# A change to a kernel

A Trainium2 kernel in raw Bass. Each change is traced through the code before it is run; then its result is given, and at the end why.

## The inputs

From the reference program:

~~~python
D_MODEL = 2048
BATCH = 1
SEQ = 256
DEPTH = 2
HEAD_DIM = 128
N_HEADS = D_MODEL // HEAD_DIM
H_DIFF = N_HEADS // 4
H_FOX = (N_HEADS - H_DIFF) // 2
H_DIL = N_HEADS - H_FOX - H_DIFF
DIFF_QK_DIM = HEAD_DIM // 2
DIFF_V_DIM = HEAD_DIM
DIL_PATTERNS = ((128, 1), (512, 4), (2048, 16))
Q_BLOCK = 128
NUM_BUCKETS = 32
MAX_DISTANCE = 2048
D_FF = 4 * D_MODEL
N_MOD = 6
RMS_EPS = 1e-6
FOX_QKV = 3 * H_FOX * HEAD_DIM
DIL_QKV = 3 * H_DIL * HEAD_DIM
DIFF_QK = 4 * H_DIFF * DIFF_QK_DIM
DIFF_V = H_DIFF * DIFF_V_DIM
P_IN = FOX_QKV + H_FOX + DIL_QKV + DIFF_QK + DIFF_V
SPLIT_IDX = [FOX_QKV, FOX_QKV + H_FOX, FOX_QKV + H_FOX + DIL_QKV, FOX_QKV + H_FOX + DIL_QKV + DIFF_QK]
kernel_name = "hybrid_fox_dilated_diff_adaln"
_drawn_inputs = setup_inputs
def setup_inputs(seed: int = 0) -> dict:
    key = jax.random.key(seed)
    ks = jax.random.split(key, 18)
    f32 = jnp.float32
    nrm = lambda k, shape, s: jax.random.normal(k, shape, f32) * s
    return {
        "x": nrm(ks[0], (BATCH, SEQ, D_MODEL), 1.0),
        "c": nrm(ks[1], (BATCH, D_MODEL), 1.0),
        "w_ada": nrm(ks[2], (DEPTH, D_MODEL, N_MOD * D_MODEL), 0.5 * D_MODEL ** -0.5),
        "b_ada": nrm(ks[3], (DEPTH, N_MOD * D_MODEL), 0.02),
        "norm1_g": 1.0 + nrm(ks[4], (DEPTH, D_MODEL), 0.05),
        "w_in": nrm(ks[5], (DEPTH, D_MODEL, P_IN), D_MODEL ** -0.5),
        "b_forget": 2.0 + nrm(ks[6], (DEPTH, H_FOX), 0.5),
        "lambda_q1": nrm(ks[7], (DEPTH, DIFF_QK_DIM), 0.1),
        "lambda_k1": nrm(ks[8], (DEPTH, DIFF_QK_DIM), 0.1),
        "lambda_q2": nrm(ks[9], (DEPTH, DIFF_QK_DIM), 0.1),
        "lambda_k2": nrm(ks[10], (DEPTH, DIFF_QK_DIM), 0.1),
        "diff_subln_g": 1.0 + nrm(ks[11], (DEPTH, DIFF_V_DIM), 0.05),
        "w_out": nrm(ks[12], (DEPTH, D_MODEL, D_MODEL), D_MODEL ** -0.5),
        "norm2_g": 1.0 + nrm(ks[13], (DEPTH, D_MODEL), 0.05),
        "w_mlp1": nrm(ks[14], (DEPTH, D_MODEL, D_FF), D_MODEL ** -0.5),
        "w_mlp2": nrm(ks[15], (DEPTH, D_FF, D_MODEL), D_FF ** -0.5),
        "rel_table": nrm(ks[16], (NUM_BUCKETS, H_DIL + H_DIFF), 0.5),
        "final_norm_g": 1.0 + nrm(ks[17], (D_MODEL,), 0.05),
    }
def setup_inputs(seed=0):
    import zlib
    import numpy as np
    out = dict(_drawn_inputs(seed))
    spreads = {}
    factors = {'lambda_q1': 3.587,
     'lambda_k1': 5.643,
     'lambda_q2': 8.0,
     'lambda_k2': 7.144,
     'diff_subln_g': 4.45}
    for name, (base, spread) in spreads.items():
        noise = np.random.default_rng([zlib.crc32(name.encode()), seed]).standard_normal(out[name].shape)
        drawn = base * np.exp(spread * noise) if base else spread * noise
        out[name] = __import__('jax').numpy.asarray(drawn.astype(out[name].dtype))
    for name, factor in factors.items():
        out[name] = (out[name] * factor).astype(out[name].dtype)
    return out
~~~

## The kernel

This version passes the check below. Parts that the changes do not touch are left out, as marked.

~~~python
from contextlib import ExitStack
import math
import numpy as np
import concourse.bass as bass
from concourse import mybir
F32 = mybir.dt.float32
F32R = mybir.dt.float32r
ALU = mybir.AluOpType
ACT = mybir.ActivationFunctionType
AX_X = mybir.AxisListType.X
P = 128
D = 2048
S = 256
DEPTH = 2
TB = S // P
KT = D // P
HD = 128
H_FOX, H_DIL, H_DIFF = 6, 6, 4
DQK = 64
# ... lines 20 to 23 left out
TOP = 3e38
NB = H_DIL + H_DIFF
NUM_BUCKETS, MAX_DISTANCE = 32, 2048
N = 512
CH = 8
RING = 4
GROUPS = 48
FF0 = 16
PART = 1024
PAIRS = 8
# ... lines 34 to 37 left out
PAIR_A, PAIR_B, PAIR_T = 0, 2, 4
NORM_BANKS = (4, 5, 2, 3, 6, 7, 4, 5)
B_T, B_Y, B_M = 4, 6, 7
# ... lines 41 to 48 stand in the diff
OUT_ORDER = ([(j, k) for j in (0, 1) for k in range(6)] + [(j, k) for j in (0, 1) for k in (6, 7)]
             + [(j, k) for j in (2, 3) for k in range(CH)])
def lam_init(layer):
# ... lines 52 to 76 left out
def trunk(nc, x, c, w_ada, b_ada, norm1_g, w_in, b_forget, lambda_q1, lambda_k1, lambda_q2, lambda_k2,
          diff_subln_g, w_out, norm2_g, w_mlp1, w_mlp2, rel_table, final_norm_g,
          hot, kinds, causal, tri, ident, flip, out):
    with ExitStack() as ctx:
# ... lines 81 to 83 left out
        def sem(name):
            return ctx.enter_context(nc.semaphore(name))
        x_res = sb("x_res", [P, TB, D])
        h_hi, h_lo = sb("h_hi", [P, KT, S], F32R), sb("h_lo", [P, KT, S], F32R)
        u_hi, u_lo = sb("u_hi", [P, KT, S], F32R), sb("u_lo", [P, KT, S], F32R)
        gate = sb("gate", [P, D])
# ... lines 90 to 93 left out
        area = sb("area", [P, 7168])
        bias = sb("bias", [P, NB, S])
        ident_sb, tri_sb = sb("ident_sb", [P, P]), sb("tri_sb", [P, P])
# ... lines 97 to 99 left out
        mods = sb("mods", [P, 2, 2, KT])
        gsc = sb("gsc", [P, KT])
# ... lines 102 to 111 left out
        ps = ctx.enter_context(nc.psum_tensor("ps", [P, 8, 512], F32))
# ... lines 113 to 115 left out
        f_row = area[:, 5376:5632]
        f_one = area[:, 4864:5376].rearrange("p (a n) -> p a n", a=2)
        pair_bias = f_one
# ... lines 119 to 125 stand in the diff
        squares = area[:, 1024:2560], area[:, 2560:3072]
        xn = area[:, 4096:6144].rearrange("p (b t n) -> p b t n", b=2, t=TB)
        h32 = area[:, 6144:7168].rearrange("p (b n) -> p b n", b=2)
# ... lines 129 to 140 left out
        w_used = sem("w_used")
# ... lines 142 to 145 left out
        mod_summed = sem("mod_summed")
        mod_out = sem("mod_out")
        out_act = sem("out_act")
        out_dve = sem("out_dve")
        gated_done = sem("gated_done")
        x_first = sem("x_first")
        sq_done = sem("sq_done")
        stat_sum, stat_ms, stat_rstd = sem("stat_sum"), sem("stat_ms"), sem("stat_rstd")
# ... lines 154 to 160 stand in the diff
        f_turned, f_tok, f_sums, f_copied, f_masked = (sem(k) for k in (
            "f_turned", "f_tok", "f_sums", "f_copied", "f_masked"))
        qk_turned, qk_copied = sem("qk_turned"), sem("qk_copied")
        scored, z_done, exp_done, rden_done, rlam_done, first_scaled, p_done = (sem(k) for k in (
            "scored", "z_done", "exp_done", "rden_done", "rlam_done", "first_scaled", "p_done"))
        p_turned, p_copied, y_done, y_hi, y_lo = (sem(k) for k in ("p_turned", "p_copied", "y_done", "y_hi", "y_lo"))
        ysq_done, yms_done, yrs_done, yn_done, yn_turned, y32_done = (sem(k) for k in (
# ... lines 168 to 174 stand in the diff
        bias_mm, dist_mm, dist_out, dist_saved, flipped_in, bias_out, lam_dot, lam_exp, lam_diff, lam_done = (sem(k) for k in (
            "bias_mm", "dist_mm", "dist_out", "dist_saved", "flipped_in", "bias_out", "lam_dot", "lam_exp", "lam_diff", "lam_done"))
        bias_taken, stood, stood_pool = sem("bias_taken"), sem("stood"), sem("stood_pool")
        y_final, s_out = sem("y_final"), sem("s_out")
        scratch = nc.dram_tensor("bias_by_distance", (NB, 383), F32).ap()
        blocks = bass.AP(tensor=scratch.tensor, offset=scratch.offset, ap=[[1, P], [383, NB], [1, S]])
        def tiles0(l):
# ... lines 182 to 190 stand in the diff
            def load_chunk(q, s, sources):
                sp.wait_ge(w_split, q + 1)
                for lo, width, src in sources:
                    sp.dma_start(w_raw[:, s, :, lo:lo + width], src).then_inc(w_landed[s], 32 // len(sources))
            def load_tile(layer, t, k, col):
                sp.wait_ge(a_done, t + 1)
                sp.dma_start(ada_raw[:, k % 4, :], w_ada[layer, k * P:(k + 1) * P, bass.ds(col, PART)])\
                  .then_inc(a_landed[k % 4], 16)
            def group(q, sources, before, tiles, loaded=0):
                for c in range(loaded, CH):
                    load_chunk(q + c, c % RING, sources(c))
                    counts, first, tile = before if c < 4 else tiles
                    at = c + 4 if c < 4 else c - 4
                    for n in range(first + sum(counts[:at]), first + sum(counts[:at + 1])):
                        tile(n)
# ... lines 206 to 246 left out
            for l in range(DEPTH):
# ... lines 248 to 251 left out
                t0 = tiles0(l)
# ... lines 253 to 266 left out
                group(chunk_no(l, 11), two(wi, COL_DIFF + 512 + S, COL_DIFF + 1024 + S), none, (TILES_11, 0, tile_c))
                tiles_c = TILES_11 + TILES_OUT
                for s, (j, k) in enumerate(OUT_ORDER):
# ... lines 270 to 290 stand in the diff
                t, j = n % TB, n // TB
                sp.wait_ge(y_final, n + 1)
                sp.dma_start(out[0, t * P:(t + 1) * P, N * j:N * j + N], x_res[:, t, N * j:N * j + N]).then_inc(s_out, 16)
            sp.wait_ge(s_out, 16 * 4 * TB)
        @block.gpsimd
        def _(pool):
            pool.sem_inc(w_split, RING)
            pool.sem_inc(w_used, RING)
# ... lines 299 to 305 left out
            def start_part(n, slot, free, layer, col):
                if free is not None:
                    pool.wait_ge(mod_summed, free)
                    pool.sem_inc(stood_pool, 1)
                pool.memset(ada_acc[:, slot, :], 0.0).then_inc(acc_zeroed, 1)
                pool.wait_ge(acc_zeroed, n + 1)
                pool.dma_start(ada_acc[0:1, slot, :], b_ada[layer:layer + 1, bass.ds(col, PART)]).then_inc(acc_bias[slot], 16)
# ... lines 313 to 319 left out
            for l in range(DEPTH):
                n0 = tiles0(l) // 16
# ... lines 322 to 327 left out
                with pool.Fori(0, 3) as i:
                    start_part(n0 + 1 + i, 1, n0 + 1 + i, l, 3 * D + PART * i)
                start_part(n0 + 4, 0, n0 + 3, l, 2 * D + PART)
                start_part(n0 + 5, 1, n0 + 4, l, 4 * D + PART)
# ... lines 332 to 345 stand in the diff
        def _(act):
            def round_chunk(q, s, turn):
                act.wait_ge(w_landed[s], 32 * turn)
                act.wait_ge(w_used, q + 1)
                act.activation(w_hi[:, s], w_raw[:, s], ACT.Copy).then_inc(w_rounded, 1)
            def group(l, g, side, take_out, last=False):
# ... lines 352 to 363 left out
            def mod_row(n, col):
                act.wait_ge(mod_summed, n + 1)
                act.activation(gate[:, bass.ds(col, N)], ps[:, B_Y, :], ACT.Copy)
                act.activation(gate[:, bass.ds(col + N, N)], ps[:, B_M, :], ACT.Copy).then_inc(mod_out, 1)
# ... lines 368 to 371 left out
            def qk_copy(pair, scale):
                act.wait_ge(qk_turned, pair + 1)
                act.activation(q_t, ps[:, B_T, :], ACT.Copy, scale=scale)
                act.activation(k_t, ps[:, B_T + 1, :], ACT.Copy).then_inc(qk_copied, 1)
            def exps(pair, maps):
                act.wait_ge(z_done, pair + 1)
                for m in range(maps):
                    for b in range(TB):
                        r = z[:, m, P * b:P + 2 * P * b]
                        last = act.activation(r, r, ACT.Exp, scale=-1.0, bias=low[:, 2 * m + b:2 * m + b + 1],
                                              accum_out=den[:, 2 * m + b:2 * m + b + 1])
                last.then_inc(exp_done, 1)
            def p_copy(pair):
                act.wait_ge(p_turned, pair + 1)
                act.activation(p_t[:, 0, :], ps[:, B_T, 0:384], ACT.Copy)
                act.activation(p_t[:, 1, :], ps[:, B_T + 1, 0:384], ACT.Copy).then_inc(p_copied, 1)
# ... lines 388 to 391 left out
            def y_squares(pair):
                act.wait_ge(y_done, pair + 1)
                for m in range(4):
                    last = act.activation(y32[:, m * P:(m + 1) * P], ps[:, B_Y, m * P:(m + 1) * P], ACT.Square,
                                          accum_out=yss[:, m:m + 1])
                last.then_inc(ysq_done, 1)
            def y_gain(l, n, k):
                act.wait_ge(yn_turned, n + 1)
                act.activation(y32, ps[:, B_M, :], ACT.Copy, scale=sub_col[:, l:l + 1]).then_inc(y32_done, 1)
                act.wait_ge(y32_done, n + 1)
                act.activation(u_hi[:, k:k + 2, :], y32.rearrange("p (a n) -> p a n", a=2), ACT.Copy).then_inc(y_hi, 1)
            def squares_ahead(n, groups):
                act.wait_ge(out_dve, groups)
                for t in range(TB):
                    if t:
                        act.wait_ge(sq_done, 4 * n + 1)
                    act.activation(squares[0], x_res[:, t, 0:3 * N], ACT.Square, accum_out=ssq[:, t, 0:1]).then_inc(sq_done, 1)
            def squares_rest(n, firsts, groups):
                for t in range(TB):
                    if t == 0:
                        act.wait_ge(x_first, firsts)
                    else:
                        act.wait_ge(out_dve, groups)
                    act.wait_ge(sq_done, 4 * n + 2 + t)
                    act.activation(squares[1], x_res[:, t, 3 * N:D], ACT.Square, accum_out=ssq[:, t, 1:2]).then_inc(sq_done, 1)
# ... lines 417 to 431 stand in the diff
            act.activation(cols[:], ps[:, B_T, 0:80], ACT.Copy).then_inc(cols_done, 1)
            act.wait_ge(lam_dot, 1)
# ... lines 434 to 445 left out
            for n in range(4):
                if n == 3:
                    for s in range(RING):
                        round_chunk(s, s, 1)
                mod_column(n, mods[:, 0, n // 2, 8 * (n % 2):8 * (n % 2) + 8])
# ... lines 451 to 458 stand in the diff
                    act.activation(wf_hi[:], wf_raw[:], ACT.Copy).then_inc(wf_rounded, 1)
                def log_forget():
# ... lines 461 to 463 left out
                    act.activation(fe, fa, ACT.Exp, scale=-1.0).then_inc(f_e, 1)
                    act.wait_ge(f_e, l + 1)
                    act.activation(fl, fe, ACT.Ln, bias=1.0).then_inc(f_l, 1)
# ... lines 467 to 474 left out
                with act.Fori(0, 3) as i:
# ... lines 476 to 478 left out
                    group(l, 3 * i + 2, mixer(2 * i + pair0, 2 * i), lambda: qkv_out(l, 3 * i + 2, 2, PAIR_B))
                    group(l, 3 * i + 3, mixer(2 * i + (pair0 + 1), 2 * i + H_FOX), lambda: qkv_out(l, 3 * i + 3, 0, PAIR_A))
                    mods2 = mods[:, 1].rearrange("p a k -> p (a k)")
# ... lines 482 to 500 stand in the diff
                    for j in range(8):
                        def squared():
                            for b in range(2):
                                u = 8 * f + (2 * (j - 1) + b)
                                act.wait_ge(relu_turned, u + 1)
                                act.wait_ge(u_split, u + 1)
                                act.activation(u32[:, b, :], ps[:, B_T + b, :], ACT.Square).then_inc(u32_done, 1)
                                act.wait_ge(u32_done, u + 1)
# ... lines 509 to 511 left out
                        def relu():
                            act.wait_ge(w_used, 8 * CH * i + (RING + chunk_no(l, FF0) + 8 * CH * first + CH * (j + 1)))
                            bank = PAIR_A if j % 2 == 0 else PAIR_B
# ... lines 515 to 538 stand in the diff
                dve.wait_ge(w_rounded, q + 1)
                dve.tensor_tensor(w_lo[:, s], w_raw[:, s], w_hi[:, s].bitcast(F32), ALU.subtract).then_inc(w_split, 1)
            def sum_tile(t, k, slot, parts):
                dve.wait_ge(a_landed[k % 4], 4 * t + 16 * (k // 4 + 1))
                if k == 0:
                    dve.wait_ge(acc_bias[slot], 16 * parts)
                dve.wait_ge(a_done, t + k + 4)
                dve.scalar_tensor_tensor(out=ada_acc[:, slot, :], in0=ada_raw[:, k % 4, :], scalar=cols[:, k:k + 1],
                                         in1=ada_acc[:, slot, :], op0=ALU.mult, op1=ALU.add).then_inc(a_done, 1)
            def group(l, g, counts, tile, side, take_out, last=False):
# ... lines 549 to 580 left out
            def diff_weights(l, pair, n):
# ... lines 582 to 592 left out
                for m in range(2):
                    for b in range(TB):
                        at = slice(P * b, P + 2 * P * b)
                        last = dve.scalar_tensor_tensor(out=z[:, m, at], in0=z[:, 2 + m, at],
# ... lines 597 to 603 left out
            def y_norm(n):
                dve.wait_ge(ysq_done, n + 1)
                dve.tensor_scalar(yms[:], yss[:], 1.0 / HD, EPS, ALU.mult, ALU.add).then_inc(yms_done, 1)
                dve.wait_ge(yrs_done, n + 1)
                for m in range(4):
                    last = dve.tensor_scalar(y32[:, m * P:(m + 1) * P], ps[:, B_Y, m * P:(m + 1) * P], yrs[:, m:m + 1],
                                             None, ALU.mult)
                last.then_inc(yn_done, 1)
            def y_split_diff(pair, k):
# ... lines 613 to 619 stand in the diff
                for t in range(TB):
# ... lines 621 to 627 stand in the diff
                dve.wait_ge(sq_done, 4 * n + 4)
                dve.tensor_tensor(ssum[:], ssq[:, :, 0], ssq[:, :, 1], ALU.add).then_inc(stat_sum, 1)
                dve.wait_ge(stat_sum, n + 1)
                dve.tensor_scalar(msq[:], ssum[:], 1.0 / D, EPS, ALU.mult, ALU.add).then_inc(stat_ms, 1)
            def scale_piece(n, s):
                if s == 0:
                    dve.wait_ge(stat_rstd, n + 1)
                if s >= 2:
                    dve.wait_ge(xt_done, 8 * n + 2 * s - 2)
                for t in range(TB):
                    last = dve.tensor_scalar(xn[:, s % 2, t, :], x_res[:, t, N * s:N * s + N], rstd[:, t:t + 1],
                                             None, ALU.mult)
                last.then_inc(xn_done, 1)
            def gain_scale(n, parts):
                dve.wait_ge(mod_out, parts)
                gain = cols[:, 16 + 32 * (n % 2) + KT * (n // 2):32 + 32 * (n % 2) + KT * (n // 2)]
# ... lines 644 to 650 stand in the diff
            def norm(n, parts):
                gain_scale(n, parts)
# ... lines 653 to 657 left out
            dve.wait_ge(s_lam, 16 * 4 * DEPTH)
            for a in range(2):
                for l in range(DEPTH):
                    last = dve.tensor_tensor_reduce(lam_junk[:, 2 * a + l], lam_sb[:, 2 * a, l], lam_sb[:, 2 * a + 1, l],
# ... lines 662 to 672 left out
            for t in range(START_TILES):
# ... lines 674 to 679 left out
                    scale_piece(0, 1)
                if t in range(54, 54 + RING):
# ... lines 682 to 688 stand in the diff
                else:
                    gain_scale(0, n0)
# ... lines 691 to 709 left out
                with dve.Fori(0, 3) as i:
                    def tile_b(first):
                        return lambda m: sum_tile(16 * i + (t0 + 16), first + m, 1, i + (in1 + 1))
                    def own_rows():
                        dve.wait_ge(f_copied, l + 1)
                        for a in range(2):
                            last = dve.tensor_scalar(f_one[0:H_FOX, a, :], f_row[0:H_FOX, :],
# ... lines 717 to 729 left out
                def tile_c(m):
                    if m < 16:
                        sum_tile(t0 + 64, m, 0, in0 + 2)
                    else:
# ... lines 734 to 764 stand in the diff
                                u, k = 8 * f + (2 * (j - 1) + b), 4 * (j - 1) + 2 * b
                                dve.wait_ge(u_rounded, u + 1)
# ... lines 767 to 806 stand in the diff
                else:
                    for i in range(2):
                        quarter(2, i)
            norm_stats(2 * DEPTH)
            dve.wait_ge(s_fin, 16)
            dve.wait_ge(stat_rstd, 2 * DEPTH + 1)
# ... lines 813 to 818 left out
        def _(pe):
# ... lines 820 to 829 left out
            def group(q, hi, lo, bank, side={}, ahead={}):
                for c in range(CH):
                    if c in ahead:
                        ahead[c]()
                    multiply(q + c, c % RING, c, hi, lo, bank, c == 0, c == CH - 1)
                    if c in side:
                        side[c]()
            def sum_columns(n, slot):
                pe.wait_ge(a_done, 16 * n + 20)
                if not (isinstance(n, int) and n == 0):
                    pe.wait_ge(mod_out, n)
                for m in range(8):
                    mm = pe.matmul(ps[:, B_M, m:m + 1], ada_acc[:, slot, m * P:(m + 1) * P], ones[:, 0:1], start=True, stop=True)
                mm.then_inc(mod_summed, 1)
            def sum_rows(n, slot):
                pe.wait_ge(a_done, 16 * n + 20)
                pe.wait_ge(mod_out, n)
                pe.matmul(ps[:, B_Y, :], ones[:, 0:P], ada_acc[:, slot, 0:N], start=True, stop=True)
                pe.matmul(ps[:, B_M, :], ones[:, 0:P], ada_acc[:, slot, N:2 * N], start=True, stop=True).then_inc(mod_summed, 1)
            def turn_piece(n, s, parts):
                pe.wait_ge(xn_done, 4 * n + s + 1)
# ... lines 851 to 857 stand in the diff
                            col = (2 * u + a) * P
                            mm = pe.transpose(ps[:, NORM_BANKS[2 * s + u], a * S + t * P:a * S + (t + 1) * P],
                                              xn[:, s % 2, t, col:col + P], ident_sb[:])
                    mm.then_inc(xt_done, 1)
            def need_h(n):
                return {c: (lambda c=c: pe.wait_ge(h_split, 8 * n + c + 1)) for c in range(CH)}
            def turn_qk(pair, outs, q, k):
                pe.wait_ge(out_act, outs)
                for b, (slot, col) in enumerate((q, k)):
                    for a in range(2):
                        for t in range(TB):
                            mm = pe.transpose(ps[:, B_T + b, a * S + t * P:a * S + (t + 1) * P],
# ... lines 870 to 900 left out
            def turn_p(pair):
                pe.wait_ge(p_done, pair + 1)
                for a in range(2):
                    for n in range(3):
                        mm = pe.transpose(ps[:, B_T + a, n * P:(n + 1) * P], z[:, a, n * P:(n + 1) * P], ident_sb[:])
                mm.then_inc(p_turned, 1)
# ... lines 907 to 922 left out
            def turn_y(n):
                pe.wait_ge(yn_done, n + 1)
                for m in range(4):
                    mm = pe.transpose(ps[:, B_M, m * P:(m + 1) * P], y32[:, m * P:(m + 1) * P], ident_sb[:])
                mm.then_inc(yn_turned, 1)
# ... lines 928 to 943 left out
            for l in range(DEPTH):
# ... lines 945 to 973 left out
                with pe.Fori(0, 3) as i:
# ... lines 975 to 987 left out
                    group(q + 2 * CH, h_hi, h_lo, PAIR_T, {6: shift_scale})
                pair = pair0 + 6
# ... lines 990 to 999 stand in the diff
                    bank = PAIR_A if j % 2 == 0 else PAIR_B
                    if k == 0:
                        if j < 2:
# ... lines 1003 to 1048 stand in the diff
    import concourse.bacc as bacc
    from concourse.bass_utils import run_bass_kernel_spmd
    nc = bacc.Bacc("TRN2", target_bir_lowering=False, num_devices=1)
# ... lines 1052 to 1059 left out
~~~

## The check

Each version is built for the chip and then run in the instruction-level simulator with its race detector on. The run must end, and the outputs must be finite and agree with the reference within bounds. A version can fail by a data race, a semaphore race, a deadlock, NaN or inf, wrong values, a read of memory that it has not written, or a refusal by the build. The simulator fills memory that was never written with NaN and refuses most reads of bytes that still belong to an earlier tile.

## Change 1, to the kernel above

~~~diff
--- before.py
+++ after.py
@@ -41,8 +41,9 @@
 TILES_0, TILES_1 = [1] * 8, [2] * 4 + [0] * 4
 TILES_B = [[1] * 6 + [0] * 2, [1] * 6 + [0] * 2, [1] * 4 + [0] * 4]
 TILES_11 = [1] * 6 + [0] * 2
-TILES_OUT = [1] * 10 + [0] * 6 + [1] * 8 + [2] * 4 + [0] * 4
-TILES_GATE2, TILES_NEXT = [1, 0, 1, 0] + [0] * 4, [1] * 4 + [0] * 4
+TILES_OUT = [1] * 10 + [0] * 2 + [1] * 16 + [0] * 4
+TILES_GATE2 = [[1] * 6 + [0] * 2, [1] * 5 + [0] * 3, [1] * 5 + [0] * 3] * 2 + [[0] * 8] * 2
+TILES_NEXT = [1, 0] * 4
 START_TILES = 64
 OWN_TILES = 128
 PARTS = (START_TILES + OWN_TILES) // 16 * DEPTH
@@ -119,7 +120,6 @@
         p_t = area[:, 5632:6400].rearrange("p (a n) -> p a n", a=2)
         y32 = area[:, 6400:6912]
         fx, fa, fe, fl, fm, lf = (area[0:H_FOX, 3072 + S * n:3072 + S * (n + 1)] for n in range(6))
-        mlp_acc = area[:, 0:4096].rearrange("p (t n) -> p t n", t=TB)
         u_tok = area[:, 4096:5120].rearrange("p (t n) -> p t n", t=TB)
         u32 = area[:, 5120:6144].rearrange("p (b n) -> p b n", b=2)
         gated = area[:, 0:1024].rearrange("p (t n) -> p t n", t=TB)
@@ -154,7 +154,8 @@
         gsc_done = sem("gsc_done")
         xn_done = sem("xn_done")
         xt_done = sem("xt_done")
-        h32_done, h_rounded, h_split = sem("h32_done"), sem("h_rounded"), sem("h_split")
+        h_even, h_odd = sem("h_even"), sem("h_odd")
+        h_rounded, h_split = sem("h_rounded"), sem("h_split")
         wf_landed, wf_rounded, wf_split = sem("wf_landed"), sem("wf_rounded"), sem("wf_split")
         f_logits, f_x, f_a, f_e, f_l, f_min, f_log = (sem(k) for k in (
             "f_logits", "f_x", "f_a", "f_e", "f_l", "f_min", "f_log"))
@@ -168,7 +169,6 @@
             "ysq_done", "yms_done", "yrs_done", "yn_done", "yn_turned", "y32_done"))
         relu_done, relu_turned, u32_done, u_rounded, u_split = (sem(k) for k in (
             "relu_done", "relu_turned", "u32_done", "u_rounded", "u_split"))
-        acc_clear, acc_gated, acc_added = sem("acc_clear"), sem("acc_gated"), sem("acc_added")
         s_const, s_rows, s_x, s_lam, s_small, s_fin = (sem(k) for k in (
             "s_const", "s_rows", "s_x", "s_lam", "s_small", "s_fin"))
         fill_done, rows_turned, cols_done = sem("fill_done"), sem("rows_turned"), sem("cols_done")
@@ -182,9 +182,7 @@
             return START_TILES + l * (OWN_TILES + START_TILES)
         def chunk_no(l, g):
             return CH * (GROUPS * l + g)
-        W_IN_GROUPS, DVE_GROUPS, GATED_GROUPS = 12, 20, 12
-        def dve_before(l, f):
-            return DVE_GROUPS * l + 4 + 4 * f
+        W_IN_GROUPS, GATED = 12, 20
         block = ctx.enter_context(nc.Block())
         @block.sync
         def _(sp):
@@ -270,21 +268,21 @@
                     load_chunk(chunk_no(l, 12) + s, s % RING, [(0, N, wo[:, 2 * k:2 * k + 2, N * j:N * j + N])])
                     for n in range(sum(tiles_c[:s + 4]), sum(tiles_c[:s + 5])):
                         tile_c(n)
-                for first in (0, 2):
-                    counts = TILES_NEXT if first else TILES_GATE2
-                    counts = [0] * 8 if first and l == DEPTH - 1 else counts
-                    with sp.Fori(0, 2) as i:
-                        def tile_e(n):
-                            if first:
-                                load_tile(l + 1, t0 + OWN_TILES + 32 * i + n, n % 16, D * i + PART * (n // 16))
-                            else:
-                                load_tile(l, t0 + 96 + 16 * i + n, n, 5 * D + PART * i)
-                        for j in range(8):
-                            if j < 4:
-                                src = lambda c: [(0, N, w1[:, 2 * c:2 * c + 2, bass.ds(D * i + (D * first + N * j), N)])]
-                            else:
-                                src = lambda c: [(0, N, w2[:, bass.ds(KT * i + (KT * first + 2 * c), 2), N * (j - 4):N * (j - 3)])]
-                            group(chunk_no(l, FF0) + 8 * CH * (first + i) + CH * j, src, none, (counts, sum(counts) * j, tile_e))
+                def quarter(f, before, counts, tile):
+                    for j in range(8):
+                        if j < 4:
+                            src = lambda c: [(0, N, w1[:, 2 * c:2 * c + 2, bass.ds(D * f + N * j, N)])]
+                        else:
+                            src = lambda c: [(0, N, w2[:, bass.ds(KT * f + 2 * c, 2), N * (j - 4):N * (j - 3)])]
+                        group(chunk_no(l, FF0) + 8 * CH * f + CH * j, src,
+                              (counts[j - 1], sum(map(sum, counts[:j - 1])), tile) if j else before,
+                              (counts[j], sum(map(sum, counts[:j])), tile))
+                quarter(0, none, TILES_GATE2,
+                        lambda n: load_tile(l, t0 + 96 + n, n % 16, 5 * D + PART * (n // 16)))
+                quarter(1, none, [none[0]] * 8, None)
+                with sp.Fori(0, 2) as i:
+                    quarter(i + 2, none, [TILES_NEXT if l < DEPTH - 1 else none[0]] * 8,
+                            lambda n: load_tile(l + 1, t0 + OWN_TILES + 32 * i + n, n % 16, D * i + PART * (n // 16)))
             sp.wait_ge(mod_summed, PARTS)
             sp.dma_start(final_g, final_norm_g.rearrange("(a n) -> a n", a=1).to_broadcast([P, D])).then_inc(s_fin, 16)
             for n in range(4 * TB):
@@ -332,14 +330,12 @@
                 for a in range(2):
                     pool.wait_ge(yms_done, 2 * l + a + 1)
                     pool.tensor_tensor(yrs[:], yms[:], half_neg[:], ALU.pow).then_inc(yrs_done, 1)
+                start_part(n0 + 6, 0, n0 + 5, l, 5 * D)
+                start_part(n0 + 7, 1, n0 + 6, l, 5 * D + PART)
                 inv_rms(2 * l + 1)
-                pool.wait_ge(h_split, 8 * (2 * l + 2))
-                pool.memset(mlp_acc, 0.0).then_inc(acc_clear, 1)
-                with pool.Fori(0, 2) as i:
-                    start_part(n0 + 6 + i, 0, n0 + 6 + i, l, 5 * D + PART * i)
                 if l < DEPTH - 1:
                     with pool.Fori(0, 2) as i:
-                        start_part(n0 + 8 + 2 * i, 0, n0 + 8 + 2 * i, l + 1, D * i)
+                        start_part(n0 + 8 + 2 * i, 0, n0 + 7 + 2 * i, l + 1, D * i)
                         start_part(n0 + 9 + 2 * i, 1, n0 + 8 + 2 * i, l + 1, D * i + PART)
             inv_rms(2 * DEPTH)
         @block.scalar
@@ -417,15 +413,18 @@
             def build_h(n):
                 act.wait_ge(gsc_done, n + 1)
                 for u in range(8):
-                    act.wait_ge(xt_done, 8 * n + u + 1)
-                    if u >= 2:
-                        act.wait_ge(h_split, 8 * n + u - 1)
-                    for a in range(2):
-                        k = 2 * u + a
-                        last = act.activation(h32[:, u % 2, a * S:(a + 1) * S], ps[:, NORM_BANKS[u], a * S:(a + 1) * S],
-                                              ACT.Identity, scale=gsc[:, k:k + 1], bias=mods[:, n % 2, 0, k:k + 1])
-                    last.then_inc(h32_done, 1)
-                    act.wait_ge(h32_done, 8 * n + u + 1)
+                    if u % 2 == 0:
+                        act.wait_ge(xt_done, 8 * n + u + 1)
+                        if u >= 2:
+                            act.wait_ge(h_split, 8 * n + u - 1)
+                        for a in range(2):
+                            k = 2 * u + a
+                            last = act.activation(h32[:, 0, a * S:(a + 1) * S], ps[:, NORM_BANKS[u], a * S:(a + 1) * S],
+                                                  ACT.Identity, scale=gsc[:, k:k + 1], bias=mods[:, n % 2, 0, k:k + 1])
+                        last.then_inc(h_even, 1)
+                        act.wait_ge(h_even, 4 * n + u // 2 + 1)
+                    else:
+                        act.wait_ge(h_odd, 4 * n + u // 2 + 1)
                     act.activation(h_hi[:, 2 * u:2 * u + 2, :], h32[:, u % 2, :].rearrange("p (a n) -> p a n", a=2),
                                    ACT.Copy).then_inc(h_rounded, 1)
             act.wait_ge(rows_turned, 1)
@@ -451,8 +450,8 @@
             for l in range(DEPTH):
                 n0, pair0, last_layer = tiles0(l) // 16, PAIRS * l, l == DEPTH - 1
                 if l:
-                    squares_ahead(2 * l, DVE_GROUPS * l - 1)
-                    squares_rest(2 * l, GATED_GROUPS * l, DVE_GROUPS * l)
+                    squares_ahead(2 * l, GATED * l - 1)
+                    squares_rest(2 * l, GATED * l, GATED * l)
                 build_h(2 * l)
                 def round_forget():
                     act.wait_ge(wf_landed, 16 * (l + 1))
@@ -482,19 +481,20 @@
                     group(l, 3 * i + 4, {5: lambda: mod_column(i + (n0 + 1), mods2[:, bass.ds(8 * i, 8)])},
                           lambda: qkv_out(l, 3 * i + 4, 1, PAIR_T))
                 pair = pair0 + 6
-                group(l, 11, {0: lambda: qk_copy(pair, DQK ** -0.5), 1: lambda: exps(pair, 4), 3: lambda: p_copy(pair),
-                              4: lambda: y_squares(pair), 6: lambda: y_gain(l, 2 * l, 12)},
+                group(l, 11, {0: lambda: qk_copy(pair, DQK ** -0.5), 2: lambda: exps(pair, 4), 5: lambda: p_copy(pair),
+                              6: lambda: y_squares(pair)},
                       lambda: qkv_out(l, 11, 2, PAIR_B))
                 pair = pair0 + 7
-                side = {0: lambda: qk_copy(pair, DQK ** -0.5), 2: lambda: exps(pair, 4), 5: lambda: p_copy(pair),
-                        6: lambda: y_squares(pair), 8: lambda: y_gain(l, 2 * l + 1, 14), 12: lambda: mod_row(n0 + 4, PART),
-                        27: lambda: squares_ahead(2 * l + 1, DVE_GROUPS * l + 3),
+                side = {0: lambda: y_gain(l, 2 * l, 12), 1: lambda: qk_copy(pair, DQK ** -0.5), 4: lambda: exps(pair, 4),
+                        7: lambda: p_copy(pair), 8: lambda: y_squares(pair), 10: lambda: y_gain(l, 2 * l + 1, 14),
+                        12: lambda: mod_row(n0 + 4, PART),
+                        27: lambda: squares_ahead(2 * l + 1, GATED * l + 3),
                         29: lambda: mod_column(n0 + 5, mods2[:, 24:32])}
                 for s in range(32):
                     q = chunk_no(l, 12) + 4 + s
                     round_chunk(q, s % RING, q // RING + 1)
                     side.get(s, lambda: None)()
-                squares_rest(2 * l + 1, GATED_GROUPS * l + 4, DVE_GROUPS * l + 4)
+                squares_rest(2 * l + 1, GATED * l + 4, GATED * l + 4)
                 build_h(2 * l + 1)
                 def quarter(first, i):
                     f = i + (4 * l + first)
@@ -515,24 +515,24 @@
                             act.activation(u_tok[:, 0, :], ps[:, bank, :], ACT.Relu)
                             act.activation(u_tok[:, 1, :], ps[:, bank + 1, :], ACT.Relu).then_inc(relu_done, 1)
                         side = {1: squared} if 1 <= j <= 4 else {}
-                        if j == 7 and not first:
-                            side[5] = lambda: mod_row(i + (n0 + 6), PART * i)
-                        if first and not last_layer and j in (4, 7):
+                        if j in (3, 6) and first == 0:
+                            side[1 if j == 6 else 2] = lambda: mod_row(n0 + 5 + j // 3, PART * (j // 6))
+                        if first == 2 and not last_layer and j in (4, 7):
                             a = j // 7
                             mods1 = mods[:, 0].rearrange("p a k -> p (a k)")
                             side[5 * a] = lambda: mod_column(2 * i + (n0 + 8 + a), mods1[:, bass.ds(16 * i + 8 * a, 8)])
                         group(l, 8 * i + (FF0 + 8 * first + j), side, relu if j < 4 else lambda: None,
                               last=last_layer and first == 2 and j == 7 and isinstance(i, int) and i == 1)
-                with act.Fori(0, 2) as i:
-                    quarter(0, i)
+                quarter(0, 0)
+                quarter(1, 0)
                 if not last_layer:
                     with act.Fori(0, 2) as i:
                         quarter(2, i)
                 else:
                     for i in range(2):
                         quarter(2, i)
-            squares_ahead(2 * DEPTH, DVE_GROUPS * DEPTH - 1)
-            squares_rest(2 * DEPTH, GATED_GROUPS * DEPTH, DVE_GROUPS * DEPTH)
+            squares_ahead(2 * DEPTH, GATED * DEPTH - 1)
+            squares_rest(2 * DEPTH, GATED * DEPTH, GATED * DEPTH)
         @block.vector
         def _(dve):
             def split_chunk(q, s):
@@ -613,7 +613,7 @@
                 dve.wait_ge(y_hi, pair + 1)
                 dve.tensor_tensor(u_lo[:, k:k + 2, :], y32.rearrange("p (a n) -> p a n", a=2),
                                   u_hi[:, k:k + 2, :].bitcast(F32), ALU.subtract).then_inc(y_lo, 1)
-            def add_gated(d, gated_before, used, bank, col):
+            def add_gated(d, used, bank, col):
                 dve.wait_ge(w_used, RING + used)
                 if not (isinstance(d, int) and d == 0):
                     dve.wait_ge(out_dve, d)
@@ -621,7 +621,7 @@
                     dve.tensor_tensor(gated[:, t, :], ps[:, bank + t, :], gate[:, col:col + N], ALU.mult)\
                        .then_inc(gated_done, 1)
                 for t in range(TB):
-                    dve.wait_ge(gated_done, 2 * gated_before + t + 1)
+                    dve.wait_ge(gated_done, 2 * d + (t + 1))
                     dve.tensor_tensor(x_res[:, t, col:col + N], x_res[:, t, col:col + N], gated[:, t, :], ALU.add)\
                        .then_inc((x_first, out_dve)[t], 1)
             def norm_stats(n):
@@ -644,7 +644,18 @@
                 dve.scalar_tensor_tensor(out=gsc[:], in0=mods[:, n % 2, 1, :], scalar=1.0, in1=gain,
                                          op0=ALU.add, op1=ALU.mult).then_inc(gsc_done, 1)
             def lows(n, s):
-                for u in (2 * s, 2 * s + 1):
+                o = 2 * s + 1
+                if s == 0:
+                    dve.wait_ge(gsc_done, n + 1)
+                dve.wait_ge(xt_done, 8 * n + o + 1)
+                if s:
+                    dve.wait_ge(h_split, 8 * n + 2 * s)
+                for a in range(2):
+                    k = 2 * o + a
+                    last = dve.tensor_scalar(h32[:, 1, a * S:(a + 1) * S], ps[:, NORM_BANKS[o], a * S:(a + 1) * S],
+                                             gsc[:, k:k + 1], mods[:, n % 2, 0, k:k + 1], ALU.mult, ALU.add)
+                last.then_inc(h_odd, 1)
+                for u in (2 * s, o):
                     dve.wait_ge(h_rounded, 8 * n + u + 1)
                     dve.tensor_tensor(h_lo[:, 2 * u:2 * u + 2, :], h32[:, u % 2, :].rearrange("p (a n) -> p a n", a=2),
                                       h_hi[:, 2 * u:2 * u + 2, :].bitcast(F32), ALU.subtract).then_inc(h_split, 1)
@@ -682,7 +693,7 @@
                     split_chunk(t - 54, t - 54)
             for l in range(DEPTH):
                 t0, n0, pair0, last_layer = tiles0(l), tiles0(l) // 16, PAIRS * l, l == DEPTH - 1
-                in0, in1 = 2 + 6 * l, 2 + 6 * l
+                in0, in1 = 2 + 5 * l, 2 + 7 * l
                 nothing = lambda: None
                 if l:
                     norm(2 * l, n0)
@@ -734,31 +745,33 @@
                         sum_tile(t0 + 80, m - 16, 1, in1 + 4)
                 pair = pair0 + 6
                 group(l, 11, TILES_11, tile_c,
-                      {1: lambda: (logits(pair, "diff", H_DIL, 4), diff_weights(l, pair, 2 * l)), 4: lambda: y_norm(2 * l),
-                       6: lambda: y_split_diff(pair, 12)}, nothing)
+                      {1: lambda: logits(pair, "diff", H_DIL, 4), 2: lambda: diff_weights(l, pair, 2 * l),
+                       6: lambda: y_norm(2 * l)}, nothing)
                 pair = pair0 + 7
-                d0, x0, q0 = DVE_GROUPS * l, GATED_GROUPS * l, chunk_no(l, 12)
-                side = {2: lambda: (logits(pair, "diff", H_DIL + 2, 4), diff_weights(l, pair, 2 * l + 1)),
-                        6: lambda: y_norm(2 * l + 1), 8: lambda: y_split_diff(pair, 14)}
+                d0, q0 = GATED * l, chunk_no(l, 12)
+                side = {0: lambda: y_split_diff(pair0 + 6, 12), 3: lambda: logits(pair, "diff", H_DIL + 2, 4),
+                        4: lambda: diff_weights(l, pair, 2 * l + 1), 8: lambda: y_norm(2 * l + 1),
+                        10: lambda: y_split_diff(pair, 14)}
                 m = sum(TILES_11)
                 for s in range(32):
-                    if s == 15:
+                    if s == 14:
                         dve.wait_ge(mod_out, n0 + 1)
-                        add_gated(d0, x0, q0 + 14, PAIR_A, 0)
-                        add_gated(d0 + 1, x0 + 1, q0 + 16, PAIR_B, N)
-                    if s == 23:
+                        add_gated(d0, q0 + 14, PAIR_A, 0)
+                    if s == 16:
+                        add_gated(d0 + 1, q0 + 16, PAIR_B, N)
+                    if s == 24:
                         dve.wait_ge(mod_out, n0 + 5)
-                        add_gated(d0 + 2, x0 + 2, q0 + 24, PAIR_A, 2 * N)
+                        add_gated(d0 + 2, q0 + 24, PAIR_A, 2 * N)
                     if s == 31:
-                        add_gated(d0 + 3, x0 + 3, q0 + 32, PAIR_B, 3 * N)
+                        add_gated(d0 + 3, q0 + 32, PAIR_B, 3 * N)
                     split_chunk(q0 + 4 + s, s % RING)
                     for _ in range(TILES_OUT[s]):
                         tile_c(m)
                         m += 1
                     side.get(s, nothing)()
                 norm(2 * l + 1, n0 + 6)
-                def quarter(first, i):
-                    f = i + (4 * l + first)
+                def quarter(f0, i):
+                    f = i + (4 * l + f0)
                     for j in range(8):
                         def split_hidden():
                             for b in range(2):
@@ -767,40 +780,27 @@
                                 dve.tensor_tensor(u_lo[:, k:k + 2, :], u32[:, b, :].rearrange("p (a n) -> p a n", a=2),
                                                   u_hi[:, k:k + 2, :].bitcast(F32), ALU.subtract).then_inc(u_split, 1)
                         def add_up():
-                            d = 4 * i + (DVE_GROUPS * l + 4 + 4 * first + j - 4)
-                            used = 8 * CH * i + (chunk_no(l, FF0) + 8 * CH * first + CH * (j + 1))
-                            bank, col = (PAIR_A if j % 2 == 0 else PAIR_B), N * (j - 4)
-                            if first:
-                                add_gated(d, 4 * i + (GATED_GROUPS * l + j), used, bank, col)
-                                return
-                            dve.wait_ge(w_used, RING + used)
-                            dve.wait_ge(acc_clear, l + 1)
-                            dve.wait_ge(out_dve, d)
-                            for t in range(TB):
-                                last = dve.tensor_tensor(mlp_acc[:, t, col:col + N], ps[:, bank + t, :],
-                                                         mlp_acc[:, t, col:col + N], ALU.add)
-                            last.then_inc(out_dve, 1)
-                        if first:
-                            counts = TILES_NEXT if not last_layer else [0] * 8
+                            if j in (4, 6) and f0 == 0:
+                                dve.wait_ge(mod_out, n0 + 5 + j // 2)
+                            add_gated(4 * i + (GATED * l + 4 * f0 + j),
+                                      8 * CH * i + (chunk_no(l, FF0) + 8 * CH * f0 + CH * (j + 1)),
+                                      PAIR_A if j % 2 == 0 else PAIR_B, N * (j - 4))
+                        if f0 == 0:
+                            counts, first = TILES_GATE2[j], sum(map(sum, TILES_GATE2[:j]))
+                            tile = lambda m: sum_tile(t0 + 96 + 16 * (first + m >= 16), (first + m) % 16,
+                                                      int(first + m >= 16), (in1 + 5 if first + m >= 16 else in0 + 3))
+                        elif f0 == 2 and not last_layer:
+                            counts = TILES_NEXT
                             slot, k0 = j // 4, 4 * (j % 4)
                             tile = lambda m: sum_tile(32 * i + (t0 + OWN_TILES + 16 * slot), k0 + m, slot,
-                                                              i + ((in0, in1)[slot] + 5))
+                                                              i + (in0 + 4, in1 + 6)[slot])
                         else:
-                            counts = TILES_GATE2
-                            tile = lambda m: sum_tile(16 * i + (t0 + 96), 2 * j + m, 0, i + (in0 + 3))
-                        group(l, 8 * i + (FF0 + 8 * first + j), counts, tile,
+                            counts, tile = [0] * 8, None
+                        group(l, 8 * i + (FF0 + 8 * f0 + j), counts, tile,
                               {1: split_hidden} if 1 <= j <= 4 else {}, add_up if j >= 4 else nothing,
-                              last=last_layer and first == 2 and j == 7 and isinstance(i, int) and i == 1)
-                with dve.Fori(0, 2) as i:
-                    quarter(0, i)
-                dve.wait_ge(mod_out, n0 + 8)
-                dve.wait_ge(out_dve, dve_before(l, 2))
-                for t in range(TB):
-                    dve.tensor_tensor(mlp_acc[:, t, :], mlp_acc[:, t, :], gate[:], ALU.mult).then_inc(acc_gated, 1)
-                for t in range(TB):
-                    dve.wait_ge(acc_gated, TB * l + t + 1)
-                    dve.tensor_tensor(x_res[:, t, :], x_res[:, t, :], mlp_acc[:, t, :], ALU.add).then_inc(acc_added, 1)
-                dve.wait_ge(acc_added, TB * (l + 1))
+                              last=last_layer and f0 == 2 and j == 7 and isinstance(i, int) and i == 1)
+                quarter(0, 0)
+                quarter(1, 0)
                 if not last_layer:
                     with dve.Fori(0, 2) as i:
                         quarter(2, i)
@@ -851,7 +851,8 @@
                 if s == 2:
                     pe.wait_ge(mod_out, parts)
                 if s == 3:
-                    pe.wait_ge(h32_done, 8 * n + 2)
+                    pe.wait_ge(h_even, 4 * n + 1)
+                    pe.wait_ge(h_odd, 4 * n + 1)
                 for u in range(2):
                     for a in range(2):
                         for t in range(TB):
@@ -990,10 +991,11 @@
                 pe.wait_ge(out_act, outs + 9)
                 group(chunk_no(l, 11), h_hi, h_lo, PAIR_B, {
                     1: lambda: turn_qk(pair, outs + 11, (0, 0), (0, S)), 2: lambda: score_diff(pair, n0 + 4),
-                    4: lambda: turn_p(pair), 5: lambda: mix_diff(pair, 1, S), 7: lambda: turn_y(2 * l)})
+                    6: lambda: turn_p(pair), 7: lambda: mix_diff(pair, 1, S)})
                 pair = pair0 + 7
-                side = {1: lambda: turn_qk(pair, outs + 12, (1, 0), (2, 0)), 3: lambda: score_diff(pair, n0 + 4),
-                        6: lambda: turn_p(pair), 7: lambda: mix_diff(pair, 2, S), 9: lambda: turn_y(2 * l + 1),
+                side = {1: lambda: turn_y(2 * l), 2: lambda: turn_qk(pair, outs + 12, (1, 0), (2, 0)),
+                        4: lambda: score_diff(pair, n0 + 4), 8: lambda: turn_p(pair), 9: lambda: mix_diff(pair, 2, S),
+                        11: lambda: turn_y(2 * l + 1),
                         13: lambda: (pe.wait_ge(y_lo, pair + 2), sum_rows(n0 + 4, 0)),
                         30: lambda: sum_columns(n0 + 5, 1)}
                 for s, (j, k) in enumerate(OUT_ORDER):
@@ -1003,46 +1005,49 @@
                             pe.wait_ge(out_act, outs + (10 if j == 0 else 12))
                             pe.wait_ge(y_lo, pair0 + 7)
                         else:
-                            pe.wait_ge(out_dve, DVE_GROUPS * l + j - 1)
+                            pe.wait_ge(out_dve, GATED * l + j - 1)
                     if j < 2 and k >= 6:
                         pe.wait_ge(y_lo, pair0 + k + 2)
                     multiply(chunk_no(l, 12) + s, s % RING, k, u_hi, u_lo, bank, k == 0, k == CH - 1)
                     side.get(s, lambda: None)()
                 for s in range(4):
                     turn_piece(2 * l + 1, s, n0 + 6)
-                for first in (0, 2):
-                    with pe.Fori(0, 2) as i:
-                        f = i + (4 * l + first)
-                        before = 4 * i + (DVE_GROUPS * l + 4 + 4 * first)
-                        for j in range(8):
-                            def turn_hidden():
-                                u = 8 * f + 2 * (j - 1)
-                                pe.wait_ge(relu_done, 4 * f + j)
-                                if j > 1:
-                                    pe.wait_ge(u32_done, u)
-                                for b in range(2):
-                                    for a in range(2):
-                                        for t in range(TB):
-                                            col = (2 * b + a) * P
-                                            mm = pe.transpose(ps[:, B_T + b, a * S + t * P:a * S + (t + 1) * P],
-                                                              u_tok[:, t, col:col + P], ident_sb[:])
-                                    mm.then_inc(relu_turned, 1)
-                            ahead, side = need_h(2 * l + 1) if j == 0 and not first else {}, {}
-                            if j in (0, 1):
-                                pe.wait_ge(out_dve, before + j - 1)
-                            if j in (6, 7):
-                                pe.wait_ge(out_dve, before + j - 5)
-                            if 1 <= j <= 4:
-                                side[2] = turn_hidden
-                            if j == 4:
-                                ahead = {0: lambda: pe.wait_ge(u_split, 8 * f + 8), 6: lambda: pe.wait_ge(u_split, 8 * f + 9),
-                                         7: lambda: pe.wait_ge(u_split, 8 * f + 10)}
-                            if first and l < DEPTH - 1 and j in (4, 7):
-                                side[1 + 5 * (j // 7)] = lambda: sum_columns(2 * i + (n0 + 8 + j // 7), j // 7)
-                            if not first and j == 7:
-                                side[6] = lambda: sum_rows(i + (n0 + 6), 0)
-                            group(8 * CH * i + (chunk_no(l, FF0) + 8 * CH * first + CH * j),
-                                  *((h_hi, h_lo) if j < 4 else (u_hi, u_lo)), PAIR_A if j % 2 == 0 else PAIR_B, side, ahead)
+                def quarter(first, i):
+                    f = i + (4 * l + first)
+                    before = 4 * i + (GATED * l + 4 + 4 * first)
+                    for j in range(8):
+                        def turn_hidden():
+                            u = 8 * f + 2 * (j - 1)
+                            pe.wait_ge(relu_done, 4 * f + j)
+                            if j > 1:
+                                pe.wait_ge(u32_done, u)
+                            for b in range(2):
+                                for a in range(2):
+                                    for t in range(TB):
+                                        col = (2 * b + a) * P
+                                        mm = pe.transpose(ps[:, B_T + b, a * S + t * P:a * S + (t + 1) * P],
+                                                          u_tok[:, t, col:col + P], ident_sb[:])
+                                mm.then_inc(relu_turned, 1)
+                        ahead, side = need_h(2 * l + 1) if j == 0 and first == 0 else {}, {}
+                        if j in (0, 1):
+                            pe.wait_ge(out_dve, before + j - 1)
+                        if j in (6, 7):
+                            pe.wait_ge(out_dve, before + j - 5)
+                        if 1 <= j <= 4:
+                            side[2] = turn_hidden
+                        if j == 4:
+                            ahead = {0: lambda: pe.wait_ge(u_split, 8 * f + 8), 6: lambda: pe.wait_ge(u_split, 8 * f + 9),
+                                     7: lambda: pe.wait_ge(u_split, 8 * f + 10)}
+                        if first == 2 and l < DEPTH - 1 and j in (4, 7):
+                            side[1 + 5 * (j // 7)] = lambda: sum_columns(2 * i + (n0 + 8 + j // 7), j // 7)
+                        if first == 0 and j in (3, 6):
+                            side[1] = lambda: sum_rows(n0 + 5 + j // 3, j // 6)
+                        group(8 * CH * i + (chunk_no(l, FF0) + 8 * CH * first + CH * j),
+                              *((h_hi, h_lo) if j < 4 else (u_hi, u_lo)), PAIR_A if j % 2 == 0 else PAIR_B, side, ahead)
+                quarter(0, 0)
+                quarter(1, 0)
+                with pe.Fori(0, 2) as i:
+                    quarter(2, i)
 _INS = ["x", "c", "w_ada", "b_ada", "norm1_g", "w_in", "b_forget", "lambda_q1", "lambda_k1", "lambda_q2", "lambda_k2",
         "diff_subln_g", "w_out", "norm2_g", "w_mlp1", "w_mlp2", "rel_table", "final_norm_g"]
 def kernel(**inputs):
~~~

### Trace

1. Hunks in order.
- Constants: TILES_OUT, TILES_GATE2 (now a row per group) and TILES_NEXT (`[1, 0] * 4`) are reshaped.
- Area views: `mlp_acc` goes. `gated` (area 0:1024) stays.
- Semaphores: `h32_done` becomes `h_even`/`h_odd`; the `acc_*` three go; counters become `GATED = 20`.
- SP: the MLP loads become `quarter(0)`, `quarter(1)`, then `Fori(0, 2)` over `quarter(i + 2)`, with tiles spread through the groups.
- Pool: parts n0+6 (slot 0) and n0+7 (slot 1) start earlier, and the memset of `mlp_acc` goes.
- ACT: `build_h` makes even pieces only, attention sides move, and `mod_row` moves to quarter 0.
- DVE: `add_gated` counts by d only, `lows` makes odd pieces, and every quarter adds through `gated`.
- PE: `turn_piece` waits on both new semaphores, attention sides move, and `sum_rows` comes at j = 3 and 6 of quarter 0.

2. Counters. Per layer `out_dve` gains 4 + 16 = 20, matching GATED. `gated_done` gains 2 per call, so `2 * d + (t + 1)` with d from 0 is right. In the loop d is `4 * i + (GATED * l + 4 * f0 + j)`: f0=0, j=4 gives 20l+4, following d0+3; f0=2, i=1, j=7 gives 20l+19. Consistent.

3. Odd pieces of h. Could DVE overwrite h32[:,1] while ACT still reads it? For s=1, `lows` first waits `h_split` 8n+2, and the earlier loop already waited `h_rounded` 8n+2, which follows ACT's copy of piece 1. In the other direction, ACT's copy of an odd u waits `h_odd` 4n + u//2 + 1. ACT's rewrite of h32[:,0] at u=2 waits `h_split` 8n+1. Both halves are ordered.

4. Operands of the new `tensor_scalar`: one PSUM input and two fp32 [P,1] scalars, output in SBUF. VectorE may read PSUM, and the scalars share a dtype. `mods` is covered by `mod_out` in `gain_scale`, and gsc by `gsc_done` n+1.

5. Banks. u=0 is bank 4 on ACT and u=1 is bank 5 on DVE, so different banks. `turn_piece` s=3 rewrites banks 4 and 5 after `h_even` and `h_odd` 4n+1. The call order inside `norm` is left out; however the old `lows(s)` also depended on `xt_done` 8n+2s+2 through `h_rounded`, so the new wait adds no later dependence on the transposes.

6. Gate rows. `mod_row(n0+6, 0)` and `mod_row(n0+7, PART)` overwrite `gate`. Has DVE finished the attention gate? ACT's `squares_rest` waits `out_dve` GATED*l+4 before it gets there. DVE waits `mod_out` n0+7 at j=4 and n0+8 at j=6, which those two rows supply. Banks 6 and 7 for `sum_rows` are free of norm pieces because j=0 waited every `h_split`. Closed.

7. Part slots. n0+6 in slot 0 waits `mod_summed` n0+5 (part n0+4 read); n0+7 in slot 1 waits n0+6 (part n0+5 read); n0+8 in slot 0 waits n0+7. Bias counts per layer: slot 0 has parts n0, n0+4, n0+6, n0+8, n0+10, five, matching `2 + 5 * l`. Slot 1 has n0+1, 2, 3, 5, 7, 9, 11, seven, matching `2 + 7 * l`.

8. SP tiles for gate 2. `group` runs `counts, first, tile = before if c < 4 else tiles` and `at = c + 4 if c < 4 else c - 4`. A group thus loads its own positions 0..3 at its chunks 4..7, and its positions 4..7 are loaded by the following group through `before`. In quarter 0 the rows sum to 6,5,5,6,5,5,0,0 = 32. Row 0 position 4 and 5 are loaded at j=1, c=0 and 1. Row 5 position 4 is loaded at j=6, c=0. All 32 are loaded.

9. SP tiles for the next layer, l=0, i=0. The call is `quarter(i + 2, none, [TILES_NEXT ...] * 8, ...)`, and j=0 takes `before` = `none`. Its definition is left out, but `none[0]` serves as the empty row in this diff.
- j=0: c=4 loads n=0, c=6 loads n=1.
- j=1: `before` = (row, 0): c=0 (at=4) loads n=2, c=2 (at=6) loads n=3; c=4 and 6 load n=4 and 5.
- j=7: c=0 and 2 load n=26 and 27, c=4 (at=0) loads n=28, c=6 (at=2) loads n=29.
Positions 4 and 6 of j=7, n=30 and 31, belong to a following group's `before`. Does one load them? The next iteration's j=0 again takes `none`, and its own callback numbers n from 0, adding 32*i, so it asks for tiles 32 onward. After i=1 the code goes on to the next layer or the tail. Nothing loads n=30 or 31. The old row `[1] * 4 + [0] * 4` used only positions 0..3, so an empty `before` was harmless there.

10. Consumer. DVE sums four tiles per group: `slot, k0 = j // 4, 4 * (j % 4)`, so j=7 sums k=12..15 of slot 1, which are n=28..31. For n=30, k=14, it runs `dve.wait_ge(a_landed[2], 4 * t + 16 * 4)` with t the base of that part (base+16). This needs a fourth load of that part into ada_raw slot 2.

11. Could a later load supply that count? The next load into slot 2 is tile base+34, and `load_tile` waits `a_done` ≥ base+35. With tiles up to base+29 summed and the offset of 4 that `a_done` carries, `a_done` is base+34. Tiles 32 and 33 pass (base+33, base+34), raising `a_landed[0]` and `a_landed[1]` only. Tile 34 waits for the sum of tile 30, which waits for `a_landed[2]`. In addition, DVE has stopped splitting chunks, so `w_split` stops and SP, ACT and PE stall; PE's `sum_columns` with `a_done` 16n+20 cannot pass either. The cycle closes.

12. The attention shift by one or two chunks keeps each producer ahead of its consumer in the printed sides (turn_y at PE 1, y_split_diff at DVE 0 after `y_hi` from ACT side 0). ACT and DVE there work four chunks ahead of PE: they handle chunk 4 + s. y_gain at ACT s=0 needs turn_y after PE chunk 1, whose weights were rounded and split in group 11's tail. No cycle is seen.

13. Ranking. Hazards in steps 2 to 8 close by counts or waits. The missing loads of n=30 and 31 stop layer 0's third quarter on every schedule, before any output. The forecast is a deadlock, with DVE waiting on `a_landed[2]` at j=7.

Verdict before the run: it deadlocks (chance of passing: 3 in 100).

### Result

The version deadlocked.

~~~text
DeadlockException: Deadlock detected!
simulate(): machine quiescent with 5 timeline(s) still parked — deadlock:
  Core 0: DVE waits for SP, SP waits for DVE.
  The program has branches, so an instruction said to be still to come may never run.
  Core 0: DVE is stuck at I-9146 (RegisterAlu, just before kernel.py:546): a_landed2 (Sem109) is 880 and must be >= 896. SP I-1429 (DMACopy, kernel.py:195) adds 16 on each pass of its loop, and SP is stuck in that loop at I-19477; 34 more instructions would add to it.
  Core 0: SP is stuck at I-19477 (FusedRegOps, just before kernel.py:192): w_split (Sem105) is 325 and must be >= 326. DVE I-8597 (TensorTensor, kernel.py:540) adds 1 on each pass of its loop, and DVE is stuck in that loop at I-9146; 395 more instructions would add to it.
  Core 0: ACT is stuck at I-19744 (FusedRegOps, just before kernel.py:359): mod_summed (Sem115) is 13 and must be >= 14. PE I-14618 (Matmult, kernel.py:842) adds 1 on each pass of its loop, and PE is stuck in that loop at I-15087; 7 more instructions would add to it.
  Core 0: PL is stuck at I-3903 (EventSemaphore, just before kernel.py:308): mod_summed (Sem115) is 13 and must be >= 14. PE I-14618 (Matmult, kernel.py:842) adds 1 on each pass of its loop, and PE is stuck in that loop at I-15087; 7 more instructions would add to it.
  Core 0: PE is stuck at I-15087 (EventSemaphore, just before kernel.py:842): a_done (Sem111) is 226 and must be >= 228. DVE I-8615 (TensorScalarPtr, kernel.py:546) adds 1 on each pass of its loop, and DVE is stuck in that loop at I-9146; 127 more instructions would add to it.
~~~

## Trying a fix

Step 9 found the fault and step 10 the wait: DVE's a_landed2, 880 against 896 (4 * 208 + 64), is tile 222, n=30. The row must leave positions 4 to 7 empty; loading the pair after each quarter would leave ACT's `mod_column` too early, so the row is restored.

~~~diff
--- before.py
+++ after.py
@@ -44,5 +44,5 @@
 TILES_OUT = [1] * 10 + [0] * 2 + [1] * 16 + [0] * 4
 TILES_GATE2 = [[1] * 6 + [0] * 2, [1] * 5 + [0] * 3, [1] * 5 + [0] * 3] * 2 + [[0] * 8] * 2
-TILES_NEXT = [1, 0] * 4
+TILES_NEXT = [1] * 4 + [0] * 4
 START_TILES = 64
 OWN_TILES = 128
~~~

SP now loads n=28 to 31 at chunks 4 to 7 of j=7, so none waits for `before`. DVE sums n=31 likely after chunk 319, ahead of ACT's `mod_column` behind chunk 321; the spaced row put it behind chunk 322, a second cycle. Slot and bias counts are unchanged and agree for i=0 and i=1. What remains is layer 1 and the final norm, which the deadlock hid, and left-out lines; a pass is likely. Chance of passing: 85 in 100.

The patched version passed the check.

The message names the missing load of n=30, and the pass agrees with it; the restored row removes the second cycle too, so the pass alone does not tell the two apart. The pass covers layer 1 and the final norm; it was not run on a chip. The patch cures it and gives up the wider spacing of the next layer's tiles. "The row must leave positions 4 to 7 empty" is too strong: only j=7, which has no following `before`, needs that. The second cycle, after chunk 322, rests on left-out lines of `group` and was not run.

## Why change 1 failed

A tile at positions 4 to 7 is loaded by the following group, so the last group of a loop body may hold none unless something after it loads them. The rule is in the code of `group`; four leading positions protected the old row. A chip would hang likewise, since DVE and SP each stand before the instructions that would raise the semaphore the other waits on (not run); the Trainium skill's page Debugging Trainium Hangs lists unsatisfiable waits as a cause.

The trace in hindsight. The forecast was right, and steps 9 and 10 decided it. Step 11 is false in one detail: "Tiles 32 and 33 pass". Tile 32 is issued at c=4 of the next j=0, but tile 33 belongs to c=6, and SP stops at c=5 on `w_split`. SP therefore never reaches tile 34's `a_done` wait; the `w_split` stall that the step adds second is the link that holds. Steps 5 and 7 rest partly on left-out lines, the order inside `norm` and the first parts of each layer. Step 12's attention sides of layer 0 ran before the stop, and those of layer 1 ran in the patched version.

To carry over. When a per-group load schedule is spread out and half of each row is issued by the following group, check who issues the last row's second half, especially where a loop iteration starts with an empty predecessor, and compare loads issued with loads awaited.
